# A change to a kernel

A Trainium2 kernel in raw Bass. Each change is traced through the code before it is run; then its result is given, and at the end why.

## The inputs

From the reference program:

~~~python
D_MODEL = 1024
BATCH = 1
SEQ = 512
DEPTH = 2
GRID_W = 64
CTX_LEN = 256
N_MIXERS = 2
N_CONV_LAYERS = (DEPTH + 1) // 2
N_ATTN_LAYERS = DEPTH // 2
CONV_WIDTH = 31
HEAD_DIM = 64
N_HEADS = D_MODEL // HEAD_DIM
N_KV_HEADS = N_HEADS // 4
GQA_GROUP = N_HEADS // N_KV_HEADS
QKV_DIM = (N_HEADS + 2 * N_KV_HEADS) * HEAD_DIM
WINDOW = 128
BLOCK = 128
ROPE_BASE = 10000.0
D_FF = 2816
FFN_CONV_WIDTH = 3
EPS = 1e-6
NEG = -1e30
DEPTH_2 = 1
MEM_LEN = 256
RMS_EPS = 1e-6
F_GROUPS = 8
F_GROUP_DIM = 64
F_WIDTH = F_GROUPS * F_GROUP_DIM
MLA_HEADS = 8
QK_NOPE_DIM = 64
QK_ROPE_DIM = 32
V_HEAD_DIM = 64
Q_LORA_RANK = 384
KV_LORA_RANK = 256
ROPE_THETA = 10000.0
Q_BLOCK = 128
MLA_OUT = MLA_HEADS * V_HEAD_DIM
MIX_WIDTH = F_WIDTH + MLA_OUT
IN_WIDTH = F_WIDTH + Q_LORA_RANK + KV_LORA_RANK + QK_ROPE_DIM
IN_SPLITS = (F_WIDTH, F_WIDTH + Q_LORA_RANK, F_WIDTH + Q_LORA_RANK + KV_LORA_RANK)
MEM_HEADS = 4
MEM_HEAD_DIM = D_MODEL // MEM_HEADS
N_EXPERTS = 16
CAPACITY_FACTOR = 2
def setup_inputs(seed=0):
    out = dict(first_inputs(seed))
    for name, value in second_inputs(seed + 1).items():
        if name != "x":
            out[name + "_2"] = value
    return out
def setup_inputs(seed=0):
    import zlib
    import numpy as np
    out = dict(_drawn_inputs(seed))
    spreads = {}
    factors = {'norm1_g': 3.033,
     'conv_b_pw1': 7.6,
     'conv_b_dw': 4.733,
     'conv_ln_g': 2.764,
     'conv_ln_b': 7.015,
     'conv_b_pw2': 5.133,
     'attn_sink': 64.0,
     'ffn_b_dw': 3.63,
     'g_mix_2': 4.56,
     'g_q_lat_2': 8.0,
     'g_kv_lat_2': 8.0,
     'g_mem_q_2': 8.0,
     'g_mem_kv_2': 8.0,
     'g_ffn_2': 4.058,
     'g_final_2': 8.017}
    for name, (base, spread) in spreads.items():
        noise = np.random.default_rng([zlib.crc32(name.encode()), seed]).standard_normal(out[name].shape)
        drawn = base * np.exp(spread * noise) if base else spread * noise
        out[name] = jnp.asarray(drawn.astype(out[name].dtype))
    for name, factor in factors.items():
        out[name] = (out[name] * factor).astype(out[name].dtype)
    return out
~~~

## The kernel

This version passes the check below. Parts that the changes do not touch are left out, as marked.

~~~python
import math
from contextlib import contextmanager
import numpy as np
import concourse.bass as bass
from concourse import mybir
F32 = mybir.dt.float32
F32R = mybir.dt.float32r
I32 = mybir.dt.int32
ACT = mybir.ActivationFunctionType
ALU = mybir.AluOpType
AX = mybir.AxisListType
P = 128
D = 1024
KD = D // P
# ... lines 15 to 30 left out
RAWS, SPLITS = 4, 2
# ... lines 32 to 36 left out
for _name, _n in (("norm1_0", 16), ("norm2_0", 16), ("norm1_1", 16), ("norm2_1", 16), ("ada_b0", 96), ("ada_b1", 96),
                  ("b_pw1", 16), ("w_dw", 8 * CONV_TAPS), ("b_dw", 8), ("ln_g", 8), ("ln_b", 8), ("b_pw2", 8),
                  ("ffn0", 44 * 4), ("ffn1", 44 * 4), ("sink", HEADS), ("g_mix", 16), ("g_mem", 16), ("g_ffn", 16),
                  ("g_q", 3), ("g_kv", 2), ("cond", 16), ("final_1", 8), ("freq", 1), ("slot", 1), ("final_2", 8)):
# ... lines 41 to 59 left out
class Program:
    def __init__(self, nc, dram):
# ... lines 62 to 65 left out
        self.raw_landed = [nc_sem(f"raw_landed{i}") for i in range(RAWS)]
# ... lines 67 to 70 left out
        self.expert_landed = [nc_sem(f"expert_landed{i}") for i in range(RAWS)]
# ... lines 72 to 82 left out
        self.RAW = self.at("RAW", [P, RAWS, SLOT], F32, at)
        at += RAWS * SLOT * 4
# ... lines 85 to 99 left out
        self.PS = nc.alloc_psum_tensor("PS", [P, 4, 1024], F32)
# ... lines 101 to 126 left out
    def prm(self, name, index=0, n=1):
        a = PARAMS[name][0]
        return self.PRM[:, bass.ds(a + index, n)]
# ... lines 130 to 140 left out
def f32(ap):
    return ap.bitcast(F32)
# ... lines 143 to 153 left out
def ahead(g, i, s, by):
    if isinstance(i, int) and 4 * i + s + by >= g.n:
# ... lines 156 to 159 left out
def load_ahead(prog, sp, g, i, s):
    to, u = ahead(g, i, s, RAWS)
    if to is None:
        return
    slot = (g.base + s) % RAWS
    sp.wait_ge(prog.weights_lo, g.base + 4 * i + s + 1)
    sp.dma_start(prog.RAW[:, slot, 0:to.length], to.src[u]).then_inc(prog.raw_landed[slot], 16)
def split_hi_ahead(prog, act, g, i, s):
    to, _ = ahead(g, i, s, SPLITS)
# ... lines 169 to 171 left out
    act.wait_ge(prog.raw_landed[at % RAWS], 16 * (i + at // RAWS + 1))
    act.wait_ge(prog.unit_done, g.base + 4 * i + s + 1)
    act.activation(prog.WHI[:, at % SPLITS, 0:to.length], prog.RAW[:, at % RAWS, 0:to.length],
                   ACT.Copy).then_inc(prog.weights_hi, 1)
def split_lo_ahead(prog, dve, g, i, s):
    to, _ = ahead(g, i, s, SPLITS)
# ... lines 178 to 182 left out
    dve.tensor_tensor(prog.WLO[:, at % SPLITS, 0:to.length], prog.RAW[:, at % RAWS, 0:to.length],
                      f32(prog.WHI[:, at % SPLITS, 0:to.length]), ALU.subtract).then_inc(prog.weights_lo, 1)
def multiply(prog, pe, g, i, s, xh, xl, segments, psum_free):
    slot = (g.base + s) % SPLITS
    pe.wait_ge(prog.weights_lo, g.base + 4 * i + s + 1)
    pe.wait_ge(psum_free, 4 * i + s + 1)
    last = None
    for k in range(g.k):
        wh = prog.WHI[:, slot, k * P:(k + 1) * P]
        wl = prog.WLO[:, slot, k * P:(k + 1) * P]
# ... lines 193 to 197 left out
def multiply_all(prog, pe, g, xh, xl, segments, psum_free, before, wait=lambda i, s: None):
# ... lines 199 to 208 left out
    for k in range(g.k):
        pe.wait_ge(before.lo, k + 1)
        for s in range(2):
            slot = (g.base + s) % SPLITS
            wh, wl = (w[:, slot, k * P:(k + 1) * P] for w in (prog.WHI, prog.WLO))
# ... lines 214 to 245 left out
class Ada:
# ... lines 247 to 261 left out
    def multiply(self, pe):
        prog, PS = self.prog, self.prog.PS
        pe.nop().then_inc(self.kept, 2)
# ... lines 265 to 280 left out
    def keep(self, act):
        act.nop().then_inc(self.turned, 2)
# ... lines 283 to 304 left out
def condition(prog, first):
    with prog.block("ada") as block:
# ... lines 307 to 309 left out
        def _(sp):
            ada.load(sp)
            sp.dma_start(prog.X[:], prog.dram["xT"]).then_inc(prog.raw_landed_x, 16)
            for u in range(RAWS):
                sp.dma_start(prog.RAW[:, u, 0:first.length], first.src[u]).then_inc(prog.raw_landed[u], 16)
# ... lines 315 to 319 left out
        def _(act):
            ada.keep(act)
            for u in range(SPLITS):
                act.wait_ge(prog.raw_landed[u], 16)
                act.activation(prog.WHI[:, u, 0:first.length], prog.RAW[:, u, 0:first.length],
                               ACT.Copy).then_inc(prog.weights_hi, 1)
        @block.vector
        def _(dve):
            ada.finish(dve, [(0, 0, 2)], [(0, 0)]).wait()
            for u in range(SPLITS):
                dve.wait_ge(prog.weights_hi, u + 1)
                dve.tensor_tensor(prog.WLO[:, u, 0:first.length], prog.RAW[:, u, 0:first.length],
                                  f32(prog.WHI[:, u, 0:first.length]), ALU.subtract).then_inc(prog.weights_lo, 1)
class Norm:
    def __init__(self, prog, gain, shift, segments):
# ... lines 335 to 343 left out
        self.rstd_done, self.normed, self.full = prog.sem("rstd"), prog.sem("normed"), prog.sem("full")
        self.hi, self.lo = prog.sem("hi"), prog.sem("lo")
    def on_scalar(self, act):
# ... lines 347 to 352 left out
        for k in range(KD):
# ... lines 354 to 359 left out
            ins.then_inc(self.full, 1)
            act.wait_ge(self.full, k + 1)
# ... lines 362 to 368 left out
    def on_vector(self, dve):
# ... lines 370 to 372 left out
        for k in range(KD + 1):
            if k < KD:
                if k >= 2:
                    dve.wait_ge(self.full, k - 1)
# ... lines 377 to 393 left out
def gated_projection(prog, g, before):
    with prog.block("pw1") as block:
        before = before()
# ... lines 397 to 420 left out
        def _(dve):
            dve.nop().then_inc(gated, 2)
# ... lines 423 to 450 left out
        def _(pe):
# ... lines 452 to 455 left out
            pe.nop().then_inc(psum_free, g.n)
# ... lines 457 to 494 left out
class LayerNormSilu:
    def __init__(self, prog):
# ... lines 497 to 499 left out
        self.full = reg.take("FULL", [P, 2, TOK])
# ... lines 501 to 505 left out
        self.normed, self.act_full = prog.sem("normed"), prog.sem("full")
        self.hi, self.lo = prog.sem("hi"), prog.sem("lo")
    def on_scalar(self, act):
# ... lines 509 to 517 left out
        for k in range(KD):
# ... lines 519 to 521 left out
            act.activation(self.full[:, k % 2, :], self.tmp[:, k % 2, :], ACT.Silu, bias=self.prog.prm("ln_b", k),
                           scale=self.prog.prm("ln_g", k)).then_inc(self.act_full, 1)
            act.wait_ge(self.act_full, k + 1)
            act.activation(self.prog.XNH[:, k, :], self.full[:, k % 2, :], ACT.Copy).then_inc(self.hi, 1)
# ... lines 526 to 535 left out
    def on_vector(self, dve):
# ... lines 537 to 544 left out
        for k in range(KD + 1):
# ... lines 546 to 551 left out
            if k >= 1:
                dve.wait_ge(self.hi, k)
                dve.tensor_tensor(self.prog.XNL[:, k - 1, :], self.full[:, (k - 1) % 2, :], f32(self.prog.XNH[:, k - 1, :]),
                                  ALU.subtract).then_inc(self.lo, 1)
def project(prog, g, xh, xl, segments, gate=None, bias=None, before=None):
    with prog.block(g.name) as block:
        before = before and before()
# ... lines 559 to 601 left out
        def _(pe):
            if before is not None:
                before.on_tensor(pe)
            pe.nop().then_inc(psum_free, 4)
            multiply_all(prog, pe, g, xh, xl, lambda u: segments, psum_free, before)
def ffn_up(prog, g, layer, group, segments, before=None):
    tok = segments[-1][1]
    with prog.block("up") as block:
        before = before and before()
# ... lines 611 to 640 left out
        def _(dve):
            dve.nop().then_inc(y_free, 2)
            dve.nop().then_inc(psum_free, 4)
# ... lines 644 to 670 left out
def collect(prog, g, segments_of, dest_of, loads=(), before=None):
    with prog.block(g.name) as block:
        before = before and before()
# ... lines 674 to 698 left out
        def _(pe):
            if before is not None:
                before.on_tensor(pe)
            pe.nop().then_inc(psum_free, 4)
            multiply_all(prog, pe, g, prog.XNH, prog.XNL, segments_of, psum_free, before)
def window_qkv(prog, g, before):
# ... lines 705 to 712 left out
    def kind(u):
        return u if isinstance(u, int) and u >= KD else 0
# ... lines 715 to 719 left out
def window_rope(prog):
    with prog.block("rope") as block:
        reg = prog.region(prog.attn.at_, prog.top)
        part = reg.take("PART", [P, 2, LAT])
# ... lines 724 to 762 left out
def window_attention(prog):
    with prog.block("attn") as block:
# ... lines 765 to 773 left out
        PS = prog.PS
# ... lines 775 to 799 left out
        def _(pe):
            pe.nop().then_inc(attended, 2)
            pe.nop().then_inc(exped, 2)
            pe.nop().then_inc(copied, 1)
            pe.nop().then_inc(out_free, 1)
            pe.nop().then_inc(turned, 2)
# ... lines 806 to 951 left out
EXPERTS, CAPACITY = 16, 64
# ... lines 953 to 976 left out
        PS = prog.PS
# ... lines 978 to 1018 left out
def latents(prog):
    with prog.block("latents") as block:
# ... lines 1021 to 1028 left out
        U, PS = prog.UT, prog.PS
        squared, summed, root, done = prog.sem("squared"), prog.sem("summed"), prog.sem("root"), prog.sem("done")
# ... lines 1031 to 1052 left out
        def _(dve):
            step = Steps(dve, done)
# ... lines 1055 to 1080 left out
def latent_attention(prog):
    with prog.block("mla") as block:
# ... lines 1083 to 1095 left out
        U, PS = prog.UT, prog.PS
# ... lines 1097 to 1103 left out
        def two(slot):
            return PS[r, slot, :].rearrange("p (h t) -> p h t", h=2)
# ... lines 1106 to 1119 left out
        def _(pe):
            pe.nop().then_inc(exped, 2)
            pe.nop().then_inc(copied, 1)
            pe.nop().then_inc(out_free, 1)
            pe.nop().then_inc(turned, 2)
# ... lines 1125 to 1178 left out
        def _(dve):
            steps = Steps(dve, step, 2 * UNITS)
            dve.nop().then_inc(roped, 1)
# ... lines 1182 to 1237 left out
def memory_attention(prog):
    with prog.block("mem") as block:
# ... lines 1240 to 1246 left out
        PS = prog.PS
# ... lines 1248 to 1259 left out
        def _(pe):
            pe.nop().then_inc(attended, 1)
            pe.nop().then_inc(exped, 2)
            pe.nop().then_inc(copied, 1)
            pe.nop().then_inc(out_free, 1)
            pe.nop().then_inc(turned, 2)
# ... lines 1266 to 1362 left out
class Moe:
    def __init__(self, prog):
# ... lines 1365 to 1367 left out
        self.RAW = prog.at("RAWM", [P, RAWS, HALF_K * 512], F32, at)
        at += RAWS * HALF_K * 512 * 4
# ... lines 1370 to 1375 left out
def router(prog):
    moe = prog.moe = Moe(prog)
    with prog.block("router") as block:
# ... lines 1379 to 1396 left out
        PS, E = prog.PS, slice(0, EXPERTS)
        halves = [(x, t, h) for t in range(NT) for x in range(2) for h in range(2)]
        @block.sync
        def _(sp):
            sp.dma_start(R[:], prog.dram["router"]).then_inc(loaded, 16)
            sp.dma_start(prog.IOTA[:], prog.dram["iota"]).then_inc(loaded, 16)
            for j in range(RAWS):
                sp.dma_start(moe.RAW[:, j, :], prog.dram["experts"][j]).then_inc(prog.expert_landed[j], 16)
# ... lines 1405 to 1466 left out
            then(dve.tensor_tensor(L[:], pl, wide(stats[:, 0, :]), ALU.subtract))
            dve.wait_ge(exped, 1)
            then(dve.reduce_sum(stats[:, 0, :], L[:], AX.X))
            then(dve.reciprocal(stats[:, 1, :], stats[:, 0, :]))
            dve.tensor_tensor(L[:], L[:], wide(stats[:, 1, :]), ALU.mult).then_inc(probs, 1)
            dve.wait_ge(rows_kept, 1)
            then(dve.tensor_copy(WORK[E, :], ROW[E, 1, :]))
            for _ in range(CAPACITY // 8):
                then(dve.max(TOP[E, :], WORK[E, :]))
                then(dve.match_replace(WORK[E, :], TOP[E, :], WORK[E, :], -1.0))
            then(dve.tensor_scalar(SEL[E, :], WORK[E, :], 0.0, None, ALU.is_lt))
            then(dve.tensor_tensor_scan(RANK[E, :], SEL[E, :], ZERO[E, :], 0.0, ALU.add, ALU.add))
            dve.tensor_tensor(ROW[E, 0, :], RANK[E, :], SEL[E, :], ALU.mult).then_inc(slots, 1)
def gather(prog):
    moe = prog.moe
    with prog.block("gather") as block:
        NT = LAT // P
        hot, gathered = prog.sem("hot"), prog.sem("gathered")
        kept = [prog.sem("kept_by_act"), prog.sem("kept_by_dve")]
        work = [(k, x) for k in range(KD) for x in range(2)]
        @block.vector
        def _(dve):
            for t in range(NT):
                dve.tensor_tensor(moe.S[:, t, :].rearrange("p (e s) -> p e s", s=CAPACITY),
                                  prog.IOTA[:].unsqueeze(1).to_broadcast([P, EXPERTS, CAPACITY]),
                                  prog.SLOT_T[:, t, :].unsqueeze(2).to_broadcast([P, EXPERTS, CAPACITY]),
                                  ALU.is_equal).then_inc(hot, 1)
            for n, (k, x) in enumerate(work):
                if n % 2 == 1:
                    dve.wait_ge(gathered, n + 1)
                    dve.tensor_copy(moe.XS[:, :, k, x * 64:(x + 1) * 64],
                                    prog.PS[:, n % 4, :].rearrange("p (e s) -> p e s", s=CAPACITY)).then_inc(kept[1], 1)
        @block.scalar
        def _(act):
            for n, (k, x) in enumerate(work):
                if n % 2 == 0:
                    act.wait_ge(gathered, n + 1)
                    act.activation(moe.XS[:, :, k, x * 64:(x + 1) * 64],
                                   prog.PS[:, n % 4, :].rearrange("p (e s) -> p e s", s=CAPACITY), ACT.Copy).then_inc(kept[0], 1)
        @block.tensor
        def _(pe):
            for n, (k, x) in enumerate(work):
                if n >= 4:
                    pe.wait_ge(kept[n % 2], n // 2 - 1)
                src = (prog.HTH, prog.HTL)[x]
                for t in range(NT):
                    if n == 0:
                        pe.wait_ge(hot, t + 1)
                    for half in range(2):
                        last = pe.matmul(prog.PS[:, n % 4, half * 512:(half + 1) * 512], src[:, t, k * P:(k + 1) * P],
                                         moe.S[:, t, half * 512:(half + 1) * 512], start=(t == 0), stop=(t == NT - 1))
                last.then_inc(gathered, 1)
def experts(prog):
    moe = prog.moe
    with prog.block("moe") as block:
        reg = prog.region(moe.scratch, prog.top)
        ROWS = reg.take("ROWS", [P, 2, LAT])
        XU, XG = reg.take("XU", [P, KD, P], F32R), reg.take("XG", [P, KD, P], F32R)
        HT = reg.take("HT", [P, KD, P], F32R)
        HS = reg.take("HS", [P, KD, CAPACITY])
        SIL = reg.take("SIL", [P, KD, CAPACITY])
        A, B = reg.take("A", [P, D]), reg.take("B", [P, D])
        YH, YL = reg.take("YH", [P, D], F32R), reg.take("YL", [P, D], F32R)
        ST = reg.take("ST", [P, LAT], F32R)
        prod = reg.take("PROD", [P, LAT])
        gate = reg.take("GATE", [P, 2])
        SUM2 = reg.take("SUM2", [P, P])
        RAW, WHI, WLO, XS, PS, X = moe.RAW, moe.WHI, moe.WLO, moe.XS, prog.PS, prog.X
        w_hi, w_lo, done = prog.sem("w_hi"), prog.sem("w_lo"), prog.sem("done")
        u_staged, g_staged = prog.sem("u_staged"), prog.sem("g_staged")
        rows_landed, hot, gated = prog.sem("rows_landed"), prog.sem("hot"), prog.sem("gated")
        a_kept, b_kept, a_turned, b_turned = (prog.sem(n) for n in ("a_kept", "b_kept", "a_turned", "b_turned"))
        silu, hidden, h_hi, h_lo, y_hi, y_lo = (prog.sem(n) for n in ("silu", "hidden", "h_hi", "h_lo", "y_hi", "y_lo"))
        scattered, added, consts, zeroed = prog.sem("scattered"), prog.sem("added"), prog.sem("consts"), prog.sem("zeroed")
        PART = 8
        ROUND, last_e = 3 * PART, EXPERTS - 1
        RING = 2 * SPLITS
        A_SLOT, B_SLOT, A_TURNED, B_TURNED, Y_SLOT = 0, 1, 2, 3, 3
        QUARTERS = (1, 2, 1, 2)
        def rounds(eng, body):
# ... lines 1547 to 1554 stand in the diff
        def _(sp):
            sp.dma_start(SUM2[:], prog.dram["sum2"]).then_inc(consts, 16)
            def load_rows(e):
                sp.dma_start(ROWS[:], prog.dram["rows"][e].partition_broadcast(P)).then_inc(rows_landed, 16)
            def load(unit, j):
                sp.wait_ge(w_lo, 2 * unit + 2 * j + 2)
                sp.dma_start(RAW[:, j % RAWS, :], prog.dram["experts"][unit + j + RAWS]).then_inc(prog.expert_landed[j % RAWS], 16)
            load_rows(0)
            for j in range(PART // 2):
                load(0, j)
            def body(e, start, n):
# ... lines 1566 to 1571 stand in the diff
                        load_rows(e + 1)
            rounds(sp, body)
        @block.gpsimd
        def _(pool):
            pool.tensor_copy(XG[:], XS[:, 0, :, :]).then_inc(g_staged, 1)
            pool.tensor_copy(XU[:], XS[:, 0, :, :]).then_inc(u_staged, 1)
            pool.wait_ge(done, PART)
            pool.tensor_copy(XG[:], XS[:, 1, :, :]).then_inc(g_staged, 1)
            with pool.Fori(0, EXPERTS - 2) as e:
                pool.wait_ge(done, ROUND * e + 2 * PART)
                pool.tensor_copy(XU[:], XS[:, e + 1, :, :]).then_inc(u_staged, 1)
                pool.wait_ge(done, ROUND * e + 3 * PART)
                pool.tensor_copy(XG[:], XS[:, e + 2, :, :]).then_inc(g_staged, 1)
            pool.wait_ge(done, ROUND * (EXPERTS - 2) + 2 * PART)
            pool.tensor_copy(XU[:], XS[:, EXPERTS - 1, :, :]).then_inc(u_staged, 1)
        @block.tensor
        def _(pe):
            def half_unit(start, h, x, slot):
                part = h % PART
# ... lines 1591 to 1596 stand in the diff
                                         stop=(k0 + k == KD - 1 and n == 1))
                last.then_inc(done, 1)
            def turn(x, slot, ready, quarter):
                for k in (2 * quarter, 2 * quarter + 1):
                    last = pe.matmul(PS[:, slot, k * P:(k + 1) * P], x[:, k * P:(k + 1) * P], SUM2[:], start=True, stop=True)
                last.then_inc(ready, 1)
            def turn_b(e, quarter):
                if quarter == 0:
                    pe.wait_ge(b_kept, e + 1)
                    pe.wait_ge(y_lo, e + 1)
                turn(B, B_TURNED, b_turned, quarter)
            def scatter(e, quarter):
                if quarter == 0:
                    pe.wait_ge(hot, e + 1)
                    pe.wait_ge(y_lo, e + 1)
                if quarter >= 2:
                    pe.wait_ge(added, 4 * e + quarter)
                for k in range(2):
                    for n, y in enumerate((YH, YL)):
                        last = pe.matmul(PS[:, QUARTERS[quarter], k * 512:(k + 1) * 512],
                                         y[:, (2 * quarter + k) * P:(2 * quarter + k + 1) * P], ST[:], start=(n == 0), stop=(n == 1))
                last.then_inc(scattered, 1)
            def body(e, start, n):
                pe.wait_ge(u_staged, e + 1)
                pe.wait_ge(added, 4 * e + 1)
                for h in range(n):
                    if n == ROUND and h == PART:
                        pe.wait_ge(g_staged, e + 2)
                    if h == n - PART:
                        pe.wait_ge(h_lo, e + 1)
                    if h < PART:
                        half_unit(start, h, XU, B_SLOT)
                    elif h < n - PART:
# ... lines 1630 to 1641 stand in the diff
                    if h in scatter_at(n):
                        pe.wait_ge(silu, e + 1)
                        scatter(e, scatter_at(n).index(h))
            pe.wait_ge(consts, 16)
            pe.wait_ge(zeroed, 3)
            pe.nop().then_inc(added, 1)
            pe.wait_ge(g_staged, 1)
            for h in range(PART):
                half_unit(0, h, XG, A_SLOT)
            rounds(pe, body)
            pe.wait_ge(added, 4 * EXPERTS + 1)
            for quarter in range(4):
                scatter(EXPERTS, quarter)
        @block.scalar
        def _(act):
            def split(units_before, start, h):
                j = h // 2
# ... lines 1659 to 1664 stand in the diff
                for h in range(n):
                    if not over(e, h + RING):
                        split(1 + 3 * e, start, h + RING)
                    if h == 7:
                        act.wait_ge(done, start + PART)
                        act.activation(B[:], PS[:, B_SLOT, :], ACT.Copy).then_inc(b_kept, 1)
# ... lines 1671 to 1677 stand in the diff
                        act.wait_ge(done, start + 2 * PART)
                        act.activation(A[:], PS[:, A_SLOT, :], ACT.Copy).then_inc(a_kept, 1)
                act.wait_ge(done, start + n)
                act.wait_ge(gated, e + 1)
                act.activation(YH[:], PS[:, Y_SLOT, :], ACT.Copy, scale=gate[:, 0:1]).then_inc(y_hi, 1)
            act.wait_ge(zeroed, 1)
            for y in (YH, YL):
                act.activation(y[:].rearrange("p (a b) -> p a b", a=2), prod[:].unsqueeze(1).to_broadcast([P, 2, LAT]),
                               ACT.Copy).then_inc(zeroed, 1)
            for h in range(RING):
                split(0, 0, h)
            for h in range(PART):
                split(0, 0, h + RING)
            act.wait_ge(done, PART)
            act.activation(A[:], PS[:, A_SLOT, :], ACT.Copy).then_inc(a_kept, 1)
            prog.use_table_of(act, ACT.Silu)
            rounds(act, body)
        @block.vector
        def _(dve):
            def split(start, h):
                j = h // 2
# ... lines 1699 to 1704 stand in the diff
                dve.wait_ge(scattered, 4 * e + quarter + 1)
                dve.tensor_tensor(X[:, 2 * quarter:2 * quarter + 2, 0:LAT],
                                  PS[:, QUARTERS[quarter], :].rearrange("p (k t) -> p k t", k=2),
                                  X[:, 2 * quarter:2 * quarter + 2, 0:LAT], ALU.add).then_inc(added, 1)
            def body(e, start, n):
                full = n == ROUND
                for h in range(n):
                    if not over(e, h + RING):
                        split(start, h + RING)
                    if h - 1 in scatter_at(n):
                        add(e, scatter_at(n).index(h - 1))
                    if h == (11 if full else 7):
                        dve.wait_ge(b_turned, 4 * e + 4)
                        dve.wait_ge(silu, e + 1)
                        dve.tensor_tensor(HS[:], PS[:, B_TURNED, :].rearrange("p (k s) -> p k s", s=P)[:, :, 0:CAPACITY],
                                          SIL[:], ALU.mult).then_inc(hidden, 1)
# ... lines 1721 to 1727 stand in the diff
                        dve.tensor_tensor_reduce(prod[:], f32(ST[:]), ROWS[:, 1, :], 1.0, 0.0, ALU.mult, ALU.add,
                                                 gate[:, 0:1]).then_inc(gated, 1)
                dve.wait_ge(y_hi, e + 1)
                dve.scalar_tensor_tensor(YL[:], PS[:, Y_SLOT, :], gate[:, 0:1], f32(YH[:]), ALU.mult, ALU.subtract).then_inc(y_lo, 1)
            dve.memset(prod[:], 0.0).then_inc(zeroed, 1)
            dve.wait_ge(zeroed, 3)
            dve.tensor_copy(ST[:], prod[:]).then_inc(hot, 1)
            dve.nop().then_inc(y_lo, 1)
            for h in range(RING):
                split(0, h)
            for h in range(PART):
                split(0, h + RING)
            rounds(dve, body)
            for quarter in range(4):
                add(EXPERTS, quarter)
def build(nc, dram, out, until=None, dump=()):
    prog = Program(nc, dram)
    gemms = {n: Gemm(n, dram[n], k) for n, k in GEMMS}
    order = list(gemms.values())
    for a, b in zip(order, order[1:]):
        b.base, a.next = a.base + a.n, b
    def mod(layer, section):
        m = prog.MOD[layer]
        return lambda u, t: m[:, bass.ds(8 * section + u, 1), t]
    def shift(layer, section):
        return prog.MOD[layer][:, 8 * section:8 * section + 8, :]
    stages = []
    add = lambda name, f: stages.append((name, f))
    add("start", lambda: start(prog))
    add("ada", lambda: condition(prog, order[0]))
    normed = lambda *a: lambda: Norm(prog, *a)
    add("pw1", lambda: gated_projection(prog, gemms["pw1"], normed(prog.GAIN[0][0], shift(0, 0), BOTH)))
    add("conv", lambda: depthwise(prog))
    add("pw2", lambda: project(prog, gemms["pw2"], prog.XNH, prog.XNL, BOTH, mod(0, 2),
                               lambda u, t: prog.G1B[:, bass.ds(u, 1), t],
                               before=lambda: LayerNormSilu(prog)))
    for grp in range(2):
        add(f"up0{grp}", lambda grp=grp: ffn_up(prog, gemms[f"up0{grp}"], 0, grp, BOTH,
                                                  None if grp else normed(prog.GAIN[0][1], shift(0, 3), BOTH)))
        add(f"down0{grp}", lambda grp=grp: project(prog, gemms[f"down0{grp}"], prog.HH, prog.HL, BOTH, mod(0, 5)))
    add("qkv", lambda: window_qkv(prog, gemms["qkv"], normed(prog.GAIN[1][0], shift(1, 0), BOTH)))
    add("rope", lambda: window_rope(prog))
    add("attn", lambda: window_attention(prog))
    add("wo", lambda: project(prog, gemms["wo"], prog.XNH, prog.XNL, LATENT, mod(1, 2)))
    for grp in range(2):
        add(f"up1{grp}", lambda grp=grp: ffn_up(prog, gemms[f"up1{grp}"], 1, grp, LATENT,
                                                  None if grp else normed(prog.GAIN[1][1], shift(1, 3), LATENT)))
        add(f"down1{grp}", lambda grp=grp: project(prog, gemms[f"down1{grp}"], prog.HH, prog.HL, LATENT, mod(1, 5)))
    add("final_1", lambda: rescale(prog, prog.prm("final_1", 0, 8)))
    add("w_in", lambda: mixing_input(prog, gemms["w_in"], normed(prog.prm3("g_mix", 2), None, LATENT)))
    add("fourier", lambda: fourier(prog))
    add("latents", lambda: latents(prog))
    add("mla", lambda: latent_attention(prog))
    add("w_out", lambda: project(prog, gemms["w_out"], prog.XNH, prog.XNL, LATENT))
    add("mem_in", lambda: memory_inputs(prog, gemms, normed(prog.prm3("g_mem", 2), None, BOTH)))
    add("mem_attn", lambda: memory_attention(prog))
    add("mem_o", lambda: project(prog, gemms["mem_o"], prog.XNH, prog.XNL, LATENT))
    add("norm_moe", lambda: norm(prog, prog.prm3("g_ffn", 2), None, LATENT))
    add("router", lambda: router(prog))
    add("gather", lambda: gather(prog))
    add("moe", lambda: experts(prog))
    add("end", lambda: rescale(prog, prog.prm("final_2", 0, 8), out))
    for name, f in stages:
        f()
        if name == until:
            break
    if dump:
        dumped = prog.sem("dumped")
        with nc.Block("dump") as block:
            @block.sync
            def _(sp):
                for get, to in dump:
                    sp.dma_start(to, get(prog)).then_inc(dumped, 16)
                sp.wait_ge(dumped, 16 * len(dump))
SCRATCH = {"rows": (EXPERTS, 2, LAT)}
GEMMS = [("pw1", 8), ("pw2", 8), ("up00", 8), ("down00", HID), ("up01", 8), ("down01", HID), ("qkv", 8), ("wo", 8),
         ("up10", 8), ("down10", HID), ("up11", 8), ("down11", HID), ("w_in", 8), ("w_out", 8), ("memq", 8), ("memk", 8), ("memv", 8),
         ("mem_o", 8)]
def units(w):
    k, m = w.shape
# ... lines 1808 to 1835 left out
def layouts(x, c, ctx, c_ctx, ada_w, ada_b, norm1_g, norm2_g, final_g, conv_w_pw1, conv_b_pw1, conv_w_dw, conv_b_dw,
# ... lines 1837 to 1879 left out
    turn = np.outer(n, n) % LAT * (2 * np.pi / LAT)
    dft = np.stack([np.cos(turn), -np.sin(turn)], axis=1) / np.sqrt(LAT)
    a["dft"] = dft.reshape(LAT // P, P, 2, LAT).transpose(1, 0, 2, 3).astype(np.float32)
    turn = np.outer(n[:64], n[:64]) % 64 * (2 * np.pi / 64)
    a["group_dft"] = np.stack([np.kron(np.eye(2), np.cos(turn)), np.kron(np.eye(2), np.sin(turn))], axis=1).astype(np.float32) / 8
# ... lines 1885 to 1911 left out
    prm["slot"] = (np.arange(P) % CAPACITY + 1.0)[:, None]
# ... lines 1913 to 1931 left out
~~~

## The check

Each version is built for the chip and then run in the instruction-level simulator with its race detector on. The run must end, and the outputs must be finite and agree with the reference within bounds. A version can fail by a data race, a semaphore race, a deadlock, NaN or inf, wrong values, a read of memory that it has not written, or a refusal by the build. The simulator fills memory that was never written with NaN and refuses most reads of bytes that still belong to an earlier tile.

## Change 1, to the kernel above

~~~diff
--- before.py
+++ after.py
@@ -1547,8 +1547,13 @@
             with eng.Fori(0, last_e) as e:
                 body(e, PART + ROUND * e, ROUND)
             body(last_e, PART + ROUND * last_e, 2 * PART)
+        PLAIN = (13, 15, 19, 22)
+        TURN_A, TURN_B = (0, 2, 4, 6), (8, 9, 10, 11)
         def scatter_at(n):
-            return (13, 15, 17, 19) if n == ROUND else (8, 9, 10, 11)
+            return (14, 16, 18, 20) if n == ROUND else (8, 9, 10, 11)
+        def plain(start, h):
+            h = h % ROUND
+            return h in PLAIN and not isinstance(start, int)
         def over(e, h):
             return isinstance(e, int) and e == last_e and h >= 2 * PART
         @block.sync
@@ -1566,6 +1571,8 @@
                 for j in range(n // 2):
                     if over(e, 2 * (j + RAWS)):
                         continue
+                    if plain(start, 2 * j) or plain(start, 2 * j + 1):
+                        sp.wait_ge(done, start + 2 * j + 2)
                     load(PART // 2 + ROUND // 2 * e, j)
                     if j == ROUND // 2 - 1:
                         sp.wait_ge(gated, e + 1)
@@ -1591,6 +1598,11 @@
                 out_half, k0 = part // 4, 2 * (part % 4)
                 pe.wait_ge(w_lo, start + h + 1)
                 for k in range(2):
+                    if plain(start, h):
+                        last = pe.matmul(PS[:, slot, out_half * 512:(out_half + 1) * 512], f32(x[:, k0 + k, :]),
+                                         RAW[:, h // 2 % RAWS, h % 2 * 1024 + k * 512:h % 2 * 1024 + (k + 1) * 512],
+                                         start=(k0 + k == 0), stop=(k0 + k == KD - 1))
+                        continue
                     for n, w in enumerate((WHI, WLO)):
                         last = pe.matmul(PS[:, slot, out_half * 512:(out_half + 1) * 512], x[:, k0 + k, :],
                                          w[:, h % RING, k * 512:(k + 1) * 512], start=(k0 + k == 0 and n == 0),
@@ -1630,12 +1642,12 @@
                         half_unit(start, h, XG, A_SLOT)
                     else:
                         half_unit(start, h, HT, Y_SLOT)
-                    if h in (0, 2, 4, 6):
+                    if h in TURN_A:
                         if h == 0:
                             pe.wait_ge(a_kept, e + 1)
-                        turn(A, A_TURNED, a_turned, h // 2)
-                    if n == ROUND and PART <= h < PART + 4:
-                        turn_b(e, h - PART)
+                        turn(A, A_TURNED, a_turned, TURN_A.index(h))
+                    if n == ROUND and h in TURN_B:
+                        turn_b(e, TURN_B.index(h))
                     if n != ROUND and h == PART - 1:
                         for quarter in range(4):
                             turn_b(e, quarter)
@@ -1659,6 +1671,9 @@
                 act.wait_ge(prog.expert_landed[j % RAWS], 16 * (units_before + j // RAWS) + 16)
                 if not (isinstance(start, int) and start == 0 and h < RING):
                     act.wait_ge(done, start + h - RING + 1)
+                if plain(start, h):
+                    act.nop().then_inc(w_hi, 1)
+                    return
                 act.activation(WHI[:, h % RING, :], RAW[:, j % RAWS, h % 2 * 1024:h % 2 * 1024 + 1024], ACT.Copy).then_inc(w_hi, 1)
             def body(e, start, n):
                 full = n == ROUND
@@ -1671,7 +1686,7 @@
                         act.wait_ge(a_turned, 4 * e + 4)
                         act.activation(SIL[:], PS[:, A_TURNED, :].rearrange("p (k s) -> p k s", s=P)[:, :, 0:CAPACITY],
                                        ACT.Silu).then_inc(silu, 1)
-                    if h == (11 if full else 7):
+                    if h == (12 if full else 7):
                         act.wait_ge(hidden, e + 1)
                         act.activation(HT[:, :, 0:CAPACITY], HS[:], ACT.Copy).then_inc(h_hi, 1)
                     if full and h == 15:
@@ -1699,6 +1714,9 @@
                 dve.wait_ge(w_hi, start + h + 1)
                 if not (isinstance(start, int) and start == 0 and h < RING):
                     dve.wait_ge(done, start + h - RING + 1)
+                if plain(start, h):
+                    dve.nop().then_inc(w_lo, 1)
+                    return
                 dve.tensor_tensor(WLO[:, h % RING, :], RAW[:, j % RAWS, h % 2 * 1024:h % 2 * 1024 + 1024],
                                   f32(WHI[:, h % RING, :]), ALU.subtract).then_inc(w_lo, 1)
             def add(e, quarter):
@@ -1721,7 +1739,7 @@
                     if h == (12 if full else 7):
                         dve.wait_ge(h_hi, e + 1)
                         dve.tensor_tensor(HT[:, :, CAPACITY:P], HS[:], f32(HT[:, :, 0:CAPACITY]), ALU.subtract).then_inc(h_lo, 1)
-                    if h == scatter_at(n)[3] + 2:
+                    if h == min(scatter_at(n)[3] + 2, n - 1):
                         dve.wait_ge(rows_landed, 16 * e + 16)
                         dve.tensor_scalar(ST[:], ROWS[:, 0, :], prog.prm("slot"), None, ALU.is_equal).then_inc(hot, 1)
                         dve.wait_ge(hot, e + 2)
~~~

### Trace

1. The hunks in order.
- Setup: adds `PLAIN = (13, 15, 19, 22)`, `TURN_A`, `TURN_B` and `plain()`. The full-round scatters move from 13, 15, 17, 19 to 14, 16, 18, 20.
- Sync: an extra wait on `done` before `load` when either half of a unit is plain.
- Tensor: for plain halves, one matmul per k, `f32(x)` by the fp32 `RAW`, replaces the WHI and WLO pair.
- Tensor: turns are indexed through the tuples, with the same trips.
- Scalar: plain halves skip the WHI copy, and a nop increments `w_hi`. The HT copy moves from trip 11 to 12.
- Vector: plain halves skip the WLO subtract, and a nop increments `w_lo`. The ST rebuild moves from trip 21 to 22 in full rounds.

2. Do the engines agree on which halves are plain?
- `plain` needs a symbolic `start`, so only the `Fori` bodies (e = 0 to 14) qualify. The prologue passes 0 and the last body an int.
- Scalar and Vector call `split(start, h + RING)` with halves 4 to 27. Halves 24 to 27 reduce to 0 to 3, none in `PLAIN`, so the next body's first four halves are split normally.
- For e = 0, halves 0 to 3 come from the prologue's `split(0, 8..11)`. For the last body they come from e = 14 as 24 to 27.
- Tensor uses h directly over 0 to 23. The sets match.

3. Are the accumulation flags kept?
- Half 13: part 5, out_half 1, k0 = 2. Half 15: part 7, k0 = 6, and its k = 1 matmul has stop. Half 19: part 3, out_half 0, k0 = 6, stop at k = 1. Half 22: part 6, out_half 1, k0 = 4.
- None has k0 = 0, so start always remains with a split half, and each bank's group still begins once.
- The output is 512 fp32 columns, one bank. Both operands are now fp32 in SBUF, writing fp32 to PSUM.
- Each half adds x times the whole weight, where the pair added x times hi plus x times lo. The 64 hi and 64 lo columns of x are untouched, and `SUM2` (halves 13 and 15) or the scatter with `ST` (halves 19 and 22) still follows. Values agree.

4. Is the `RAW` index right, and has the slot landed?
- Half 13 reads `RAW[:, 6 % 4 = 2, 1024:2048]` in two 512 pieces. Half 22 reads slot 11 % 4 = 3 from column 0. The unit base 4 + 12e is a multiple of 4, so the slot agrees with `load` and `split`.
- Before its nop Scalar still runs `act.wait_ge(prog.expert_landed[j % RAWS], ...)`. Vector waits `w_hi` at start + h + 1, and Tensor waits `w_lo` at start + h + 1. The landing therefore reaches Tensor through those counts.

5. Can a load overwrite `RAW` under Tensor's read?
- `load` waits only on `w_lo`, which a nop now advances without any read by Tensor.
- The added line is `sp.wait_ge(done, start + 2 * j + 2)`. Half h raises `done` to start + h + 1, so half 2j + 1 gives start + 2j + 2.
- It fires for j = 6, 7, 9, 11, exactly the units of halves 13, 15, 19 and 22. The Trainium skill's TensorE page says matmuls complete in program order, so the slot is free.

6. Does that wait starve anyone?
- Load j = 6 brings halves 20 and 21 after `done` start + 14. Scalar wants half 20 at trip 16, where it also waits for `done` start + 17. The load's condition comes first.
- Load j = 11 waits start + 24, and brings the next body's halves 6 and 7. Scalar needs half 30 - 24 = 6 at its next trip 2, while `done` start + 24 needs only current halves.
- The following `gated` wait is met by Vector's trip 22, which needs `done` start + 23 and half 26, loaded after start + 20. No cycle.

7. Does the moved HT copy close a cycle?
- Scalar trip 12 issues `split(16)` before waiting on `hidden`. Vector trip 11 makes `hidden`, needing `b_turned` from Tensor's half 11.
- Vector trip 12 splits 16, then waits `h_hi`, then makes `h_lo`.
- Tensor waits `h_lo` at h = 16, and both splits of 16 need only `done` start + 13. Open at both ends, so no cycle.

8. Do the scatters keep their order?
- Vector adds at 15, 17, 19, 21. Trip 15 splits 19 first, needing `done` start + 16. Tensor gets there after the scatter at 14.
- Quarter 2 at h = 18 waits `added` 4e + 2, which is the add at trip 15. Quarter 3 at h = 20 waits 4e + 3, the add at trip 17.
- Quarters 0 and 2 write slot 1. B was copied out of it before `turn_b` waited `b_kept` at h = 8. Quarters 1 and 3 write slot 2 after the `silu` wait. Y writes slot 3 only after `h_lo`, which follows the Vector read of `B_TURNED`.

9. Is ST rebuilt under a scatter?
- The last add, at trip 21, waits `scattered` 4e + 4. The rebuild at trip 22 follows it.
- In the last body min(13, 15) is 13, after the add at 12.
- YH is rewritten after `done` start + n, later than the scatter at 20 in Tensor's order.

10. Can a skipped slot be read stale?
- Half 13 leaves WHI and WLO slot 1 holding half 9's values, which nobody reads. Half 17 rewrites the slot after `done` start + 14.

11. What about the nops' increments? Scalar issues the half 12 copy with a `w_hi` increment, waits `done` start + 10, then runs `act.nop().then_inc(w_hi, 1)` for half 13.
- The Trainium skill's PSUM page warns that a nop increment fires on dispatch of earlier work, not its completion. `done` start + 10 does not imply that half 12's copy has ended.
- So the nop could lift `w_hi` to start + 13 early and let Vector read WHI slot 0 too soon. The same holds for `w_lo`, the half 12 subtract and Tensor.
- No printed line orders the copy before the nop. Scalar and Vector queues are strict FIFO for engine instructions, but that does not cover a sequencer nop. This stays open: a hazard if the nop is modelled as sequencer-only, harmless if it retires in queue order.

12. Ranking. Steps 2 to 10 close. The one exposure is step 11, which would be a semaphore race (C), and could also show as a data race on WHI or WLO. The riskiest new access is Tensor's read of `RAW`, closed by `sp.wait_ge(done, start + 2 * j + 2)`. The forecast is a pass, with the nop increments as a substantial reservation.

Verdict before the run: it passes the check (chance of passing: 58 in 100).

### Result

The version failed with a semaphore race.

~~~text
SemaphoreRace: Activation (I-18054) increments semaphore 152:w_hi_31 from 21 to 22 and is not ordered after DVE (I-18289)'s wait for it >= 21, which can be met by Activation (I-18049) (incremented it to 21) and also by this update: on hardware the wait may pass after either.
~~~

## Trying a fix

Step 11 found it. In body e = 0, `start` is 8: I-18054 is half 13's nop, raising `w_hi_31` 21 to 22; I-18049 is half 12's copy, which I-18289 awaits. Self-waits must chain each nop's update; `w_lo` has the same slip.

~~~diff
--- before.py
+++ after.py
@@ -1673,5 +1673,7 @@
                     act.wait_ge(done, start + h - RING + 1)
                 if plain(start, h):
+                    act.wait_ge(w_hi, start + h)
                     act.nop().then_inc(w_hi, 1)
+                    act.wait_ge(w_hi, start + h + 1)
                     return
                 act.activation(WHI[:, h % RING, :], RAW[:, j % RAWS, h % 2 * 1024:h % 2 * 1024 + 1024], ACT.Copy).then_inc(w_hi, 1)
@@ -1716,5 +1718,7 @@
                     dve.wait_ge(done, start + h - RING + 1)
                 if plain(start, h):
+                    dve.wait_ge(w_lo, start + h)
                     dve.nop().then_inc(w_lo, 1)
+                    dve.wait_ge(w_lo, start + h + 1)
                     return
                 dve.tensor_tensor(WLO[:, h % RING, :], RAW[:, j % RAWS, h % 2 * 1024:h % 2 * 1024 + 1024],
~~~

The wait for `start + h` puts each nop after the increments that earlier waits count; the wait for `start + h + 1` stands between the nop and the next copy or subtract. Counts are unchanged, and half h - 1 was issued one trip earlier on the same engine, so neither wait can block for good. What remains is a fault hidden behind this one, such as Tensor's fp32 reads of `RAW`; the orderings traced for them look closed. Chance of passing: 84 in 100.

The patched version passed the check.

The pass confirms the cure: the first wait in each pair holds a nop's increment back until the counted ones are in. "Self-waits must chain each nop's update" is too strong: a real engine instruction could carry the increment. The message did not ask for the second waits, and neither they nor the `w_lo` pair ran alone. The engine cannot queue past a plain half during the previous copy or subtract; not run on a chip.

## Why change 1 failed

An increment that a wait did not count, and that could meet it in place of a counted one, is safe only when ordered after that wait or after the increments it counted. The Trainium skill's PSUM page lets a nop's increment overtake the engine instruction before it, so a chip would be exposed too (not run). Before the change both counts came from `act.activation` and `dve.tensor_tensor`, engine instructions in strict FIFO queues.

The trace in hindsight. Step 11 left its own finding open, "harmless if it retires in queue order", and step 12 forecast a pass.

The open half was already settled by the page that step 11 cited. That page classes a nop as sequencer-only and says its increment is not a completion signal, so strict FIFO among engine instructions gives no cover. The printed `if plain(start, h):` branch has no wait on `w_hi` itself, which was enough to forecast a semaphore race instead of a pass.

The patched version guards the `w_lo` twin that step 11 also raised with `dve.wait_ge(w_lo, start + h)`; no run shows that twin failing on its own.

Step 5 takes `done` as proof that Tensor has finished with the slot. That holds, and the recounted figures in steps 3, 6, 8 and 9 hold as well.

To carry over. When an engine instruction that increments a counted semaphore is replaced by a nop with the same increment, check that, for each wait that does not count it, the nop's increment is ordered after that wait or after the increments which that wait counts. A wait by the same engine for the count left by its previous engine instruction is one way to get the second.
